# A change to a kernel

A Trainium2 kernel in raw Bass. Each change is traced through the code before it is run; then its result is given, and at the end why.

## The inputs

From the reference program:

~~~python
D_MODEL = 1024
BATCH = 1
SEQ = 256
DEPTH = 1
HEAD_DIM = 64
Q_BLOCK = 128
RMS_EPS = 1e-6
NEG_INF = -1e30
FORCE_SCORE = 1e9
N_BUCKETS = 32
BUCKET_EXACT = 16
BUCKET_MAX_DIST = 2048
A_HEADS = 4
A_CMP_LEN = 32
A_CMP_STRIDE = 16
A_PHI_HIDDEN = 128
A_SEL_BLOCK = 64
A_SEL_TOPK = 16
A_WINDOW = 512
B_GROUPS = ((128, 1), (512, 4), (2048, 16))
B_HEADS_PER_GROUP = 2
B_HEADS = B_HEADS_PER_GROUP * len(B_GROUPS)
C_HEADS = 4
D_HEADS = 4
D_Q_LORA = 256
D_KV_LORA = 128
D_NOPE = 64
D_ROPE = 32
D_VDIM = 64
ROPE_THETA = 10000.0
D_FF = 2816
FFN_CONV_WIDTH = 3
N_BRANCHES = 4
IN_SPLITS = (
    A_HEADS * HEAD_DIM,
    6 * HEAD_DIM,
    3 * A_HEADS,
    3 * B_HEADS * HEAD_DIM,
    3 * C_HEADS * HEAD_DIM,
    C_HEADS,
    D_Q_LORA,
    D_KV_LORA,
    D_ROPE,
)
D_IN = sum(IN_SPLITS)
A_OUT = A_HEADS * HEAD_DIM
B_OUT = B_HEADS_PER_GROUP * HEAD_DIM
C_OUT = C_HEADS * HEAD_DIM
D_OUT = D_HEADS * D_VDIM
DEPTH_2 = 2
CHUNK = 64
N_MEM = 256
EPS = 1e-6
IDX_HEADS = 8
def setup_inputs(seed=0):
    out = dict(first_inputs(seed))
    for name, value in second_inputs(seed + 1).items():
        if name != "x":
            out[name + "_2"] = value
    return out
def setup_inputs(seed=0):
    import zlib
    import numpy as np
    out = dict(_drawn_inputs(seed))
    spreads = {}
    factors = {'mla_q_norm': 3.219,
     'l0_ffn1_norm_2': 7.658,
     'l0_mix_norm_2': 3.895,
     'l0_a_q_norm_2': 8.0,
     'l0_a_k_norm_2': 8.0,
     'l0_idx_k_norm_2': 6.261,
     'l0_b_q_norm_2': 8.0,
     'l0_b_k_norm_2': 8.0,
     'l0_b_lq1_2': 8.0,
     'l0_b_lk1_2': 8.0,
     'l0_b_lq2_2': 21.416,
     'l0_b_subln_2': 8.0,
     'l0_mem_norm_2': 8.0,
     'l0_mem_src_norm_2': 8.0,
     'l0_mem_q_norm_2': 8.0,
     'l0_mem_k_norm_2': 8.0,
     'l0_ffn2_norm_2': 8.0,
     'l1_ffn1_norm_2': 8.0,
     'l1_mix_norm_2': 8.0,
     'l1_c_q_norm_2': 8.0,
     'l1_c_k_norm_2': 8.0,
     'l1_c_rel_bias_2': 4.272,
     'l1_mem_norm_2': 8.0,
     'l1_mem_src_norm_2': 8.0,
     'l1_mem_q_norm_2': 8.0,
     'l1_mem_k_norm_2': 8.0,
     'l1_ffn2_norm_2': 32.293,
     'l0_b_lk2_2': 8.0}
    for name, (base, spread) in spreads.items():
        noise = np.random.default_rng([zlib.crc32(name.encode()), seed]).standard_normal(out[name].shape)
        drawn = base * np.exp(spread * noise) if base else spread * noise
        out[name] = jnp.asarray(drawn.astype(out[name].dtype))
    for name, factor in factors.items():
        out[name] = (out[name] * factor).astype(out[name].dtype)
    return out
~~~

## The kernel

This version passes the check below. Parts that the changes do not touch are left out, as marked.

~~~python
import math
import numpy as np
import concourse.bass as bass
from concourse import mybir
F32 = mybir.dt.float32
F32R = mybir.dt.float32r
ACT = mybir.ActivationFunctionType
ALU = mybir.AluOpType
AX = mybir.AxisListType
P = 128
S = 256
NB = S // P
D = 1024
KT = D // P
DH = 64
FF = 2816
FT = FF // P
# ... lines 18 to 20 left out
HALF = 512
SLOT = 2048
RING = 4
# ... lines 24 to 46 left out
CONST = Columns(ident=P, upto=P, ones=P, causal=S, cmp_mask=30, cmp_valid=2, cos=2 * 16, sin=2 * 16)
TABLE = Columns(hot_rel=TOE, hot_t5=TOE, rel_mask=TOE)
PARAM = Columns(mla_q=2, mla_kv=1, a_q=1, a_k=1, idx_k=1, b_q=1, b_k=1, subln=1, c_q=1, c_k=1,
# ... lines 50 to 53 left out
def constants():
    c = np.zeros((P, CONST.n), np.float32)
    p = np.arange(P)
    CONST(c, "ident")[:] = np.eye(P)
# ... lines 58 to 84 left out
class Matrix:
    def __init__(self, first, count, width):
        self.first, self.count, self.width = first, count, width
        self.per = SLOT // width
        self.slots = -(-count // self.per)
    def slot(self, i):
        return self.first + i // self.per
    def offset(self, i):
        return i % self.per * self.width
# ... lines 94 to 102 left out
def first_in_columns():
# ... lines 104 to 115 left out
    rows = (h64(kv, 3) + h64(kv, 5) + list(range(640, 652)) + list(range(b + 768, b + 1152))
            + list(range(c + 512, c + 768)) + list(range(2572, 2576)) + list(range(2576, 2992)))
    return tiles, rows
# ... lines 119 to 122 left out
def stream_plan():
    plan = [("in_t", 15 * KT, P), ("in_n", 3 * KT, HALF), ("mla", 3, HALF), ("phi", 32, P)]
    for i in range(4):
        plan += [(f"branch{i}", 2 if i == 1 else 4, HALF), (f"gate{i}", 2 * KT, HALF)]
    plan += [("w_o", 2 * KT, HALF), ("up", FT * 2 * KT, P), ("down", 2 * FT, HALF)]
    for layer in range(2):
        plan += [(f"up1_{layer}", FT * 2 * KT, P), (f"down1_{layer}", 2 * FT, HALF)]
        if layer == 0:
            plan += [("even", 7 * KT, HALF), ("even_tail", KT, S), ("even_out", 2 * KT, HALF)]
        else:
            plan += [("odd", 6 * KT, HALF), ("odd_out", 2 * KT, HALF)]
        plan += [(f"wkv{layer}", 2 * KT, HALF), (f"wq{layer}", KT, HALF), (f"wo{layer}", 8, HALF)]
        plan += [(f"up2_{layer}", FT * 2 * KT, P), (f"down2_{layer}", 2 * FT, HALF)]
    out, first = {}, 0
    for name, count, width in plan:
        out[name] = Matrix(first, count, width)
        first += out[name].slots
    return out, first
def pack_stream(x):
    plan, slots = stream_plan()
    out = np.zeros((slots, P, SLOT), np.float32)
    def pairs(g, u):
        g, u = by_chunk(g, P), by_chunk(u, P)
        return [piece for f in range(FT) for piece in g[f * KT:(f + 1) * KT] + u[f * KT:(f + 1) * KT]]
    w_in = x["w_in"][0]
    tiles, rows = first_in_columns()
    pieces = {"in_t": by_chunk(w_in[:, tiles], P), "in_n": by_chunk(w_in[:, rows], HALF)}
    w1 = [x[n][0].reshape(32, DH, P) for n in ("nsa_phi_k_w1", "nsa_phi_v_w1")]
    pieces["phi"] = [np.concatenate([w[i] for w in w1], 0) for i in range(32)]
    pieces["mla"] = by_chunk(x["mla_w_uq"][0], HALF) + by_chunk(x["mla_w_ukv"][0], HALF)
    for i, n in enumerate("abcd"):
# ... lines 154 to 175 left out
    for name, m in plan.items():
        assert len(pieces[name]) == m.count, name
        for i, piece in enumerate(pieces[name]):
            at = m.offset(i)
            out[m.slot(i), :, at:at + piece.shape[1]] = piece
# ... lines 181 to 205 left out
def pack_rows(x):
    first = [x[n][0] for n in ("norm_attn_pre", "norm_ffn_pre", "norm_attn_post", "norm_ffn_post")]
    rest = [x[f"l{layer}_{n}_2"] for layer in range(2)
            for n in ("ffn1_norm", "mix_norm", "mem_src_norm", "mem_norm", "ffn2_norm")]
    return np.stack(first + rest)
# ... lines 211 to 213 left out
NAMES = ["squares_ready", "sums_ready", "means_ready", "roots_ready", "rows_scaled", "tiles_turned",
         "turned_by_act", "turned_by_dve", "highs_ready", "banks_filled", "drained_by_act", "drained_by_dve",
         "gates_ready", "hidden_ready", "convolved", "scores_ready", "logits_ready", "probs_ready",
         "probs_turned", "probs_copied", "out_ready", "out_taken", "inputs_ready", "partial_ready",
# ... lines 218 to 220 left out
        self.engine, self.sem, self.n = engine, sem, 0
    def __call__(self, instruction):
        self.n += 1
        instruction.then_inc(self.sem, 1)
        self.engine.wait_ge(self.sem, self.n)
class Core:
    def __init__(self, nc, stream):
# ... lines 228 to 233 stand in the diff
        raw_at = self.top
        self.raw = t("raw", [P, RING, SLOT])
        self.low = self.over("low", [P, RING, SLOT], F32R, raw_at)
        self.high = t("high", [P, RING, SLOT], F32R)
        self.h = t("h", [P, NB, D])
        self.xh = t("xh", [P, KT, S], F32R)
        self.xl = t("xl", [P, KT, S], F32R)
# ... lines 241 to 248 left out
        self.t = t("t", [P, 24, S])
        self.oh = self.over("oh", [P, KT, S], F32R, turned)
        self.ol = self.over("ol", [P, KT, S], F32R, turned + KT * S * 4)
        xn = self.xn_at = self.top
        self.xn = t("xn", [P, NB, D])
        self.latent_h = self.over("latent_h", [P, 3, S], F32R, xn)
        self.latent_l = self.over("latent_l", [P, 3, S], F32R, xn + 3 * S * 4)
        self.forget = self.over("forget", [P, NB, 4, S], F32, xn)
        self.taken = self.over("taken", [P, NB, S], F32, xn)
        work = self.top
        self.logit = t("logit", [P, 2, 2, S])
        self.prob = t("prob", [P, 2, 2, S])
        self.prob_t = t("prob_t", [P, 2, 4, P])
        self.square = self.over("square", [P, 3, D], F32, work)
        self.bias = t("bias", [P, 16, S])
        self.gain = t("gain", [P, D])
        self.gain2 = t("gain2", [P, D])
        self.const = t("const", [P, CONST.n])
        self.param = t("param", [P, PARAM.n])
        self.stat = t("stat", [P, 80])
        self.nmax = t("nmax", [P, 64])
        self.den = t("den", [P, 64])
        self.rden = t("rden", [P, 64])
        self.small = t("small", [P, 192])
        self.ident = CONST(self.const, "ident")
        self.products = self.u[:, 1, 2600:3368].rearrange("p (b g h d) -> p b g h d", b=NB, g=3, h=2)
        self.bank = [nc.alloc_psum_tensor(f"bank{i}", [P, HALF], F32) for i in range(8)]
        sem = nc.alloc_semaphore
        self.slot_loaded = [sem(f"slot_loaded{i}") for i in range(RING)]
        self.high_split, self.low_split, self.slot_used = sem("high_split"), sem("low_split"), sem("slot_used")
# ... lines 279 to 281 left out
        self.act_next = self.dve_next = 0
        self.loads = 0
    def tile(self, name, shape, dtype=F32):
        size = int(np.prod(shape[1:])) * 4
        out = self.nc.alloc_sbuf_tensor_at(name, shape, dtype, offset=self.top)
        self.top += -(-size // 64) * 64
        assert self.top <= self.limit, (name, self.top, self.limit)
        return out
    def over(self, name, shape, dtype, at):
        return self.nc.alloc_sbuf_tensor_at(name, shape, dtype, offset=at)
    def split_high(self, act, last):
        for n in range(self.act_next, min(last + LEAD, self.slots - 1) + 1):
            act.wait_ge(self.slot_loaded[n % RING], 16 * (n // RING + 1))
            act.activation(self.high[:, n % RING, :], self.raw[:, n % RING, :], ACT.Copy).then_inc(self.high_split, 1)
            self.act_next = n + 1
# ... lines 297 to 302 stand in the diff
    def piece(self, pe, m, i, width=None):
        if i % m.per == 0:
            pe.wait_ge(self.low_split, m.slot(i) + 1)
        at, r = m.offset(i), m.slot(i) % RING
        cut = slice(at, at + (width or m.width))
        return self.high[:, r, cut], self.low[:, r, cut]
    def release(self, instruction, m, i):
        if m.ends_slot(i):
# ... lines 311 to 313 left out
    def wait_output(self, engine, m, i, s, others):
        if m.ends_slot(i):
            engine.wait_ge(self.slot_used, m.slot(i) + 1)
        else:
            engine.wait_ge(s["banks_filled"], others)
def mm3(pe, out, left, right, start, stop):
    (lh, ll), (rh, rl) = left, right
    pe.matmul(out, lh, rh, start=start, stop=False)
    pe.matmul(out, lh, rl, start=False, stop=False)
    return pe.matmul(out, ll, rh, start=False, stop=stop)
def mm(pe, out, left, right, start, stop):
    return pe.matmul(out, left, right, start=start, stop=stop)
class Stage:
    def __init__(self, core):
        self.core = core
# ... lines 329 to 336 left out
class Setup(Stage):
# ... lines 338 to 341 left out
    def gpsimd(self, pool, s):
# ... lines 343 to 347 left out
        pool.dma_start(c.gain[:, :], self.dram["rows"][0:1, :].to_broadcast([P, D])).then_inc(c.loaded, 16)
# ... lines 349 to 354 left out
    def tensor(self, pe, s):
        c = self.core
        pe.wait_ge(c.loaded, 80)
        mm(pe, c.bank[0][0:10, 0:TOE], PARAM(c.param, "rel")[0:32], TABLE(self.table, "hot_rel")[0:32],
           True, True).then_inc(s["out_ready"], 1)
        mm(pe, c.bank[1][0:12, 0:TOE], PARAM(c.param, "t5")[0:32], TABLE(self.table, "hot_t5")[0:32],
# ... lines 361 to 373 left out
class Loads:
    def __init__(self, *pairs):
        self.pairs = pairs
    def start(self, core, pool):
        for dst, src in self.pairs:
            pool.dma_start(dst, src).then_inc(core.loaded, 16)
            core.loads += 1
    def finish(self, core, pool):
        pool.wait_ge(core.loaded, 16 * core.loads)
def spread(rows, wide):
    heads = rows.shape[0]
    return wide[0:heads], bass.AP(tensor=rows.tensor, offset=rows.offset, ap=[[TOE, heads], [0, P], [1, TOE]])
def toeplitz(wide, heads):
    return bass.AP(tensor=wide.tensor, offset=wide.offset + P - 1, ap=[[TOE - 1, P], [P * TOE, heads], [1, S]])
class Turn(Stage):
    def __init__(self, core, segments, groups, loads=None):
# ... lines 390 to 392 left out
        for src, *_ in segments:
            self.at.append(cols)
            cols += src.shape[1]
        self.cols = cols
        assert cols <= 80
        self.by = [("act", "dve") if g[3] == "pair" else (("act",) if i % 2 == 0 else ("dve",))
                   for i, g in enumerate(groups)]
    def drained(self, engine, g):
        return sum(engine in b for b in self.by[:g + 1])
    def gpsimd(self, pool, s):
        if self.loads:
            self.loads.start(self.core, pool)
            self.loads.finish(self.core, pool)
    def tensor(self, pe, s):
        c = self.core
        for g, (need, sources, width, kind, dst, gain) in enumerate(self.groups):
# ... lines 409 to 415 left out
            for j, src in enumerate(sources):
                last = pe.transpose(c.bank[g % 4][0:width, j * P:(j + 1) * P], src, self.core.ident)
            last.then_inc(s["tiles_turned"], 1)
    def scalar(self, act, s):
        c = self.core
        for i, (src, dst, gain, factor) in enumerate(self.segments):
            if i >= 3:
                act.wait_ge(s["sums_ready"], i - 2)
            h, w = src.shape[1], src.shape[2]
            sq = c.square[:, i % 3, 0:h * w].rearrange("p (h w) -> p h w", w=w)
            act.activation(sq, src, ACT.Square).then_inc(s["squares_ready"], 1)
# ... lines 427 to 429 left out
        for g, (need, sources, width, kind, dst, gain) in enumerate(self.groups):
            if "act" not in self.by[g]:
                continue
# ... lines 433 to 435 left out
            if gain is None:
                i = act.activation(out, ps, ACT.Copy)
            else:
                i = act.activation(out, ps, ACT.Copy, scale=gain)
            i.then_inc(s["turned_by_act"], 1)
    def vector(self, dve, s):
        c = self.core
        step = Steps(dve, s["dve_step"])
        for i, (src, dst, gain, factor) in enumerate(self.segments):
            h, w = src.shape[1], src.shape[2]
# ... lines 446 to 450 left out
        for i, (src, dst, gain, factor) in enumerate(self.segments):
            h, w = src.shape[1], src.shape[2]
# ... lines 453 to 456 left out
        if self.segments:
            dve.sem_inc(s["means_ready"], 1)
            dve.wait_ge(s["roots_ready"], 1)
            step(dve.reciprocal(c.stat[:, 0:self.cols], c.stat[:, 0:self.cols]))
        for i, (src, dst, gain, factor) in enumerate(self.segments):
            h, w = src.shape[1], src.shape[2]
            dst = src if dst is None else dst
            r = c.stat[:, self.at[i]:self.at[i] + h]
            if gain is not None:
                m = dve.scalar_tensor_tensor(dst[:, 0, :], src[:, 0, :], r, gain, ALU.mult, ALU.mult)
            elif h == 1:
                m = dve.tensor_scalar(dst[:, 0, :], src[:, 0, :], r, None, ALU.mult)
            else:
                m = dve.tensor_tensor(dst, src, r.unsqueeze(2).to_broadcast([P, h, w]), ALU.mult)
            m.then_inc(s["rows_scaled"], 1)
        for g, (need, sources, width, kind, dst, gain) in enumerate(self.groups):
            if "dve" not in self.by[g]:
                continue
            ps = c.bank[g % 4][0:width, 0:len(sources) * P].rearrange("p (n q) -> p n q", q=P)
            dve.wait_ge(s["tiles_turned"], g + 1)
            if kind == "pair":
                dve.wait_ge(s["turned_by_act"], self.drained("act", g))
                hi = dst[0].bitcast(F32)
                if gain is None:
# ... lines 481 to 483 left out
            elif gain is None:
# ... lines 485 to 488 left out
def norm_turn(core, src, gain, dst_h, dst_l, loads=None, norm=True):
    segments, groups = [], []
    for b in range(NB):
        rows = src[:, b:b + 1, :]
        if norm:
            segments.append((rows, core.xn[:, b:b + 1, :], gain, 1.0))
        rows = core.xn[:, b, :] if norm else src[:, b, :]
# ... lines 496 to 501 left out
    def __init__(self, core, name, tiles, loads=None):
        super().__init__(core)
        self.m, self.tiles, self.loads = core.plan[name], tiles, loads
        self.last = [(t + 1) * KT - 1 for t in range(tiles)]
# ... lines 506 to 534 left out
class Project(Stage):
    def __init__(self, core, x, jobs, loads=None):
# ... lines 537 to 544 left out
    def tensor(self, pe, s):
        c = self.core
        xh, xl = self.x
        for n, (m, i0, kts, width, dst) in enumerate(self.jobs):
# ... lines 549 to 563 left out
        for n, (m, i0, kts, width, dst) in enumerate(self.jobs):
# ... lines 565 to 569 left out
        for n, (m, i0, kts, width, dst) in enumerate(self.jobs):
# ... lines 571 to 573 left out
class Residual(Stage):
    def __init__(self, core, name, x, kts, factor=1.0, gain=None, loads=None):
        super().__init__(core)
        self.m, self.x, self.kts, self.factor, self.gain, self.loads = core.plan[name], x, kts, factor, gain, loads
    def gpsimd(self, pool, s):
        if self.loads:
            self.loads.start(self.core, pool)
            self.loads.finish(self.core, pool)
    def tensor(self, pe, s):
        c, m = self.core, self.m
        xh, xl = self.x
        for k in range(self.kts):
            self.input_wait(pe, s, k)
            for half in range(2):
                i = 2 * k + half
                w = c.piece(pe, m, i)
                for b in range(NB):
                    cut = slice(b * P, (b + 1) * P)
                    last = mm3(pe, c.bank[4 + 2 * b + half][:, :], (xh[:, k, cut], xl[:, k, cut]), w,
# ... lines 593 to 596 left out
    def scalar(self, act, s):
        c = self.core
        c.split_high(act, self.m.slot(self.m.count - 1))
        if self.gain is None:
            return
        act.wait_ge(c.slot_used, self.m.slot(self.m.count - 1) + 1)
# ... lines 603 to 608 left out
    def vector(self, dve, s):
        c = self.core
        c.split_low(dve, self.m.slot(self.m.count - 1))
        step = Steps(dve, s["dve_step"])
        dve.wait_ge(c.slot_used, self.m.slot(self.m.count - 1) + 1)
        if self.gain is not None:
# ... lines 615 to 621 left out
        for b in range(NB):
            for half in range(2):
                ps = c.bank[4 + 2 * b + half][:, :]
                cut = slice(half * HALF, (half + 1) * HALF)
                if self.gain is None:
# ... lines 627 to 631 left out
class Ffn(Residual):
    def __init__(self, core, up, down, factor=1.0, gain=None, conv=False, loads=None):
        super().__init__(core, down, (core.hh, core.hl), FT, factor, gain, loads)
        self.up, self.conv = core.plan[up], conv
    def tensor(self, pe, s):
        c = self.core
        for f in range(FT):
            if f >= 4:
                pe.wait_ge(s["hidden_ready"], f - 3)
            for part in range(2):
                for k in range(KT):
                    i = (2 * f + part) * KT + k
                    last = mm3(pe, c.bank[f % 4][:, part * S:(part + 1) * S], c.piece(pe, self.up, i),
                               (c.xh[:, k, :], c.xl[:, k, :]), k == 0, k == KT - 1)
# ... lines 646 to 649 left out
    def buffers(self, f):
        c = self.core
        gate, value = c.square[:, 0, (f % 2) * HALF:(f % 2) * HALF + S], c.square[:, 0, (f % 2) * HALF + S:(f % 2 + 1) * HALF]
        return gate, value, c.square[:, 1, (f % 2) * S:(f % 2 + 1) * S], c.square[:, 2, (f % 2) * S:(f % 2 + 1) * S]
    def scalar(self, act, s):
        c = self.core
        w = PARAM(c.param, "conv_w").rearrange("p (j f) -> p j f", j=3)
        bias = PARAM(c.param, "conv_b")
        for f in range(FT):
            c.split_high(act, self.up.first + f)
            ps = c.bank[f % 4]
            gate, value, silu, product = self.buffers(f)
            act.wait_ge(c.slot_used, self.up.first + f + 1)
            if f >= 2:
                act.wait_ge(s["gates_ready"], f - 1)
            if self.conv:
                act.activation(gate, ps[:, 0:S], ACT.Identity, bias=bias[:, f:f + 1], scale=w[:, 2, f:f + 1])
                act.activation(value, ps[:, S:HALF], ACT.Identity, bias=bias[:, FT + f:FT + f + 1],
                               scale=w[:, 2, FT + f:FT + f + 1]).then_inc(s["partial_ready"], 1)
# ... lines 669 to 675 left out
    def vector(self, dve, s):
# ... lines 677 to 679 left out
        for f in range(FT):
            c.split_low(dve, self.up.first + f)
            ps = c.bank[f % 4]
            gate, value, silu, product = self.buffers(f)
            if self.conv:
                dve.wait_ge(s["partial_ready"], f + 1)
                for j in (1, 0):
                    back = 2 - j
                    for part, buf, col in ((0, gate, f), (1, value, FT + f)):
                        i = dve.scalar_tensor_tensor(buf[:, back:S], ps[:, part * S:(part + 1) * S - back],
                                                     w[:, j, col:col + 1], buf[:, back:S], ALU.mult, ALU.add)
                        if j == 1 or part == 0:
# ... lines 692 to 698 left out
            dve.tensor_tensor(product, silu, value if self.conv else ps[:, S:HALF], ALU.mult)\
# ... lines 700 to 704 left out
class Merge(Stage):
    TILES = ((0, 1), (2,), (3, 4), (5, 6))
    def tensor(self, pe, s):
        c = self.core
        for n in range(4):
            branch, gate = c.plan[f"branch{n}"], c.plan[f"gate{n}"]
# ... lines 711 to 713 left out
            for half in range(2):
                for j, k in enumerate(kts):
                    i = half * len(kts) + j
                    w = c.piece(pe, branch, i)
                    for b in range(NB):
                        cut = slice(b * P, (b + 1) * P)
                        last = mm3(pe, c.bank[4 + 2 * half + b][:, :], (c.oh[:, k, cut], c.ol[:, k, cut]), w,
                                   j == 0, j == len(kts) - 1)
                    c.release(last, branch, i)
            for half in range(2):
                for k in range(KT):
                    i = half * KT + k
                    w = c.piece(pe, gate, i)
                    for b in range(NB):
                        cut = slice(b * P, (b + 1) * P)
                        last = mm3(pe, c.bank[2 * half + b][:, :], (c.xh[:, k, cut], c.xl[:, k, cut]), w,
                                   k == 0, k == KT - 1)
                    c.release(last, gate, i)
    def scalar(self, act, s):
        c = self.core
        for n in range(4):
            gate = c.plan[f"gate{n}"]
            for half in range(2):
                c.split_high(act, gate.first + 2 * half + 1)
                act.wait_ge(c.slot_used, gate.first + 2 * half + 2)
# ... lines 739 to 744 left out
    def vector(self, dve, s):
        c = self.core
        step = Steps(dve, s["dve_step"])
        for n in range(4):
            gate = c.plan[f"gate{n}"]
            for half in range(2):
                c.split_low(dve, gate.first + 2 * half + 1)
# ... lines 752 to 762 left out
class Unit:
    def __init__(self, q, k, v, parts, scale, dv, finish, cols, bias=None, minus=False, extra=None):
        self.q, self.k, self.v, self.parts, self.scale, self.dv = q, k, v, parts, scale, dv
        self.finish, self.cols, self.bias, self.minus, self.extra = finish, cols, bias, minus, extra
        self.n, self.nk = len(q), sum(parts)
class Attention(Stage):
    def __init__(self, core, units, before=None, loads=None):
        super().__init__(core)
        self.units, self.before, self.loads = units, before, loads
    def gpsimd(self, pool, s):
        if self.loads:
            self.loads.start(self.core, pool)
            self.loads.finish(self.core, pool)
    def scores(self, i):
        u = self.units[i]
        return self.core.bank[i % 2][:, :].rearrange("p (n k) -> p n k", n=2)[:, 0:u.n, 0:u.nk]
    def tensor(self, pe, s):
        c, units = self.core, self.units
        def score(i):
            u = units[i]
            if i >= 2:
                pe.wait_ge(s["logits_ready" if units[i - 2].bias is not None else "probs_ready"], i - 1)
            ps = self.scores(i)
            for j in range(u.n):
                last = mm(pe, ps[:, j, :], u.q[j], u.k[j], True, True)
            last.then_inc(s["scores_ready"], 1)
        score(0)
        score(1)
        for i, u in enumerate(units):
            pe.wait_ge(s["probs_ready"], i + 1)
            if i >= 2:
                pe.wait_ge(s["probs_copied"], i - 1)
            for j in range(u.n):
                for t, size in enumerate(u.parts):
                    at = (j * len(u.parts) + t) * P
                    last = pe.transpose(c.bank[2 + i % 2][0:size, at:at + P],
                                        c.prob[:, i % 2, j, t * P:t * P + size], c.ident)
            last.then_inc(s["probs_turned"], 1)
            if i + 2 < len(units):
                score(i + 2)
            pe.wait_ge(s["probs_copied"], i + 1)
            if i >= 2:
                pe.wait_ge(s["out_taken"], i - 1)
            for j in range(u.n):
                for t, size in enumerate(u.parts):
                    last = mm(pe, c.bank[4 + i % 2][:, j * u.dv:(j + 1) * u.dv],
                              c.prob_t[0:size, i % 2, j * len(u.parts) + t, :], u.v[j][t],
                              t == 0, t == len(u.parts) - 1)
            last.then_inc(s["out_ready"], 1)
    def scalar(self, act, s):
        c, units = self.core, self.units
        c.split_high(act, -LEAD)
        def exp(i):
            u = units[i]
            act.wait_ge(s["logits_ready"], i + 1)
            if i >= 2:
                act.wait_ge(s["probs_turned"], i - 1)
            for j in range(u.n):
                src, scale = (c.logit[:, i % 2, j, 0:u.nk], 1.0) if u.bias is not None else (self.scores(i)[:, j, :], u.scale)
                col = u.cols.start + j * (u.cols.step or 1)
                last = act.activation(c.prob[:, i % 2, j, 0:u.nk], src, ACT.Exp, bias=c.nmax[:, col:col + 1],
                                      scale=scale, accum_out=c.den[:, col:col + 1])
            last.then_inc(s["probs_ready"], 1)
        exp(0)
        for i, u in enumerate(units):
            if i + 1 < len(units):
                exp(i + 1)
            act.wait_ge(s["probs_turned"], i + 1)
            if i >= 2:
                act.wait_ge(s["out_ready"], i - 1)
            size, tiles = u.parts[0], u.n * len(u.parts)
            act.activation(c.prob_t[0:size, i % 2, 0:tiles, :],
                           c.bank[2 + i % 2][0:size, 0:tiles * P].rearrange("p (n q) -> p n q", q=P),
                           ACT.Copy).then_inc(s["probs_copied"], 1)
    def vector(self, dve, s):
        c, units = self.core, self.units
        step = Steps(dve, s["dve_step"])
        def logits(i):
            u = units[i]
            dve.wait_ge(s["scores_ready"], i + 1)
            if i >= 2:
                dve.wait_ge(s["probs_ready"], i - 1)
            ps = self.scores(i)
            if u.bias is None:
                step(dve.tensor_reduce(c.nmax[:, u.cols], ps, AX.X, ALU.max, negate=True))
                dve.tensor_scalar(c.nmax[:, u.cols], c.nmax[:, u.cols], u.scale, None, ALU.mult)\
                   .then_inc(s["logits_ready"], 1)
                return
            t = c.logit[:, i % 2, 0:u.n, 0:u.nk]
            step(dve.scalar_tensor_tensor(t, ps, u.scale, u.bias, ALU.mult, ALU.subtract if u.minus else ALU.add))
            if u.extra is not None:
                step(dve.tensor_tensor(t, t, u.extra, ALU.add))
            dve.tensor_reduce(c.nmax[:, u.cols], t, AX.X, ALU.max, negate=True).then_inc(s["logits_ready"], 1)
        logits(0)
        for i, u in enumerate(units):
            if i + 1 < len(units):
                logits(i + 1)
            dve.wait_ge(s["out_ready"], i + 1)
            if i:
                dve.wait_ge(s["out_taken"], i)
            ps = c.bank[4 + i % 2][:, 0:u.n * u.dv].rearrange("p (n d) -> p n d", n=u.n)
            u.finish(dve, step, u, ps).then_inc(s["out_taken"], 1)
def scaled(core, dst, factor=None, add=False):
    def finish(dve, step, u, ps):
        r = core.rden[:, u.cols]
        step(dve.reciprocal(r, core.den[:, u.cols]))
        if factor is not None:
            step(dve.tensor_tensor(r, r, factor, ALU.mult))
        if not add:
            return dve.tensor_tensor(dst, ps, r.unsqueeze(2).to_broadcast([P, u.n, u.dv]), ALU.mult)
        for j in range(u.n):
            col = u.cols.start + j * (u.cols.step or 1)
            last = dve.scalar_tensor_tensor(dst[:, j, :], ps[:, j, :], core.rden[:, col:col + 1], dst[:, j, :],
                                            ALU.mult, ALU.add)
        return last
    return finish
def kept(core, dst):
    return lambda dve, step, u, ps: dve.tensor_copy(dst, ps)
class Compress(Stage):
    def __init__(self, core):
        super().__init__(core)
        c = core
        self.m = c.plan["phi"]
        free = c.u[:, 0, 2600:3720]
        self.x = free[:, 0:512].rearrange("p (l c) -> p l c", c=16)
        self.xh = c.over("blocks_h", [P, 32, 16], F32R, c.xn_at)
        self.xl = c.over("blocks_l", [P, 32, 16], F32R, c.xn_at + 512 * 4)
# ... lines 890 to 892 left out
        self.lf = free[:, 560:568].rearrange("p (b h) -> p b h", b=NB)
        self.t1 = free[:, 576:584].rearrange("p (b h) -> p b h", b=NB)
        self.t2 = free[:, 592:600].rearrange("p (b h) -> p b h", b=NB)
        self.cq = free[:, 608:616].rearrange("p (b h) -> p b h", b=NB)
        self.spread = c.square[:, 0, :].rearrange("p (b h q) -> p b h q", b=NB, h=4)
        self.gates = core.small[:, 96:96 + 24].rearrange("p (b g) -> p b g", b=NB)
        self.cmp_gates = core.small[:, 128:136].rearrange("p (b h) -> p b h", b=NB)
    def tensor(self, pe, s):
# ... lines 901 to 909 stand in the diff
        upto, ones = CONST(c.const, "upto"), CONST(c.const, "ones")
        mm(pe, c.bank[2][:, 0:4], upto, self.lf[:, 0, :], True, True)
        mm(pe, c.bank[2][:, 4:8], ones, self.lf[:, 0, :], True, False)
        mm(pe, c.bank[2][:, 4:8], upto, self.lf[:, 1, :], False, True).then_inc(s["scores_ready"], 1)
        for h in range(4):
            ps = c.bank[3 + h // 2][:, (h % 2) * S:(h % 2 + 1) * S]
            mm(pe, ps[:, 0:P], self.spread[:, 0, h, :], upto, True, True)
            mm(pe, ps[:, P:S], self.spread[:, 0, h, :], ones, True, False)
            last = mm(pe, ps[:, P:S], self.spread[:, 1, h, :], upto, False, True)
        last.then_inc(s["scores_ready"], 1)
        pe.wait_ge(s["gates_ready"], 1)
        mm(pe, c.bank[5][:, 0:16], PARAM(c.param, "w2k"), self.g[:, 0, :], True, True)
        mm(pe, c.bank[6][0:16, 0:DH], self.g[:, 1, :], PARAM(c.param, "w2v"), True, True).then_inc(s["out_ready"], 1)
    def scalar(self, act, s):
        c = self.core
        act.wait_ge(s["convolved"], 1)
        act.activation(self.xh[:, :, :], self.x, ACT.Copy).then_inc(s["highs_ready"], 1)
        c.split_high(act, self.m.first + self.m.slots - 1)
# ... lines 928 to 930 left out
        step(act.activation(self.t2, self.t2, ACT.Exp, scale=-1.0))
        act.activation(self.t2, self.t2, ACT.Ln, bias=1.0).then_inc(s["means_ready"], 1)
# ... lines 933 to 935 left out
        act.wait_ge(c.slot_used, self.m.first + self.m.slots)
        act.activation(self.g[:, 0, :], c.bank[0][:, 0:16], ACT.Gelu_apprx_tanh)
        act.activation(self.g[:, 1, :], c.bank[1][:, 0:16], ACT.Gelu_apprx_tanh).then_inc(s["gates_ready"], 1)
    def vector(self, dve, s):
# ... lines 940 to 944 left out
        for part in range(2):
            cut = slice(16 * part, 16 * part + 16)
            last = dve.tensor_tensor(self.x[:, cut, 0:15], tok[:, :, part:part + 15],
# ... lines 948 to 950 left out
        dve.tensor_tensor(self.xl[:, :, :], self.x, self.xh[:, :, :].bitcast(F32), ALU.subtract)\
           .then_inc(s["inputs_ready"], 1)
        bias = PARAM(c.param, "f_bias")
        for b in range(NB):
            last = dve.tensor_tensor(self.t1[:, b, :], c.u[:, b, 780:784], bias, ALU.add)
        last.then_inc(s["sums_ready"], 1)
        c.split_low(dve, self.m.first + self.m.slots - 1)
# ... lines 958 to 969 left out
        for b in range(NB):
            nk = (b + 1) * P
            for h in range(4):
                ps = c.bank[3 + h // 2][:, (h % 2) * S:(h % 2) * S + nk]
                dve.scalar_tensor_tensor(c.forget[:, b, h, 0:nk], ps, self.cq[:, b, h:h + 1], causal[:, S - nk:S],
# ... lines 975 to 1004 left out
class Dilated(Stage):
    def __init__(self, core, kept_products, base):
# ... lines 1007 to 1010 left out
        self.nm, self.den = shape(c.nmax[:, cut]), shape(c.den[:, cut])
# ... lines 1012 to 1016 left out
    def scalar(self, act, s):
        act.wait_ge(s["inputs_ready"], 1)
        for b in range(NB):
            last = act.activation(self.e[:, b], self.e[:, b], ACT.Exp)
        last.then_inc(s["probs_ready"], 1)
    def vector(self, dve, s):
# ... lines 1023 to 1029 left out
        dve.wait_ge(s["probs_ready"], 1)
# ... lines 1031 to 1048 left out
class Select(Stage):
    def __init__(self, core, q, k, weights):
# ... lines 1051 to 1054 left out
        self.score = c.square[:, 1, 0:HALF].rearrange("p (b k) -> p b k", b=NB)
        self.best = c.square[:, 1, HALF:HALF + 16].rearrange("p (b k) -> p b k", b=NB)
        self.w = c.square[:, 2, 0:16].rearrange("p (b h) -> p b h", b=NB)
        self.units = [(b, pair) for b in range(NB) for pair in ((0, 2), (1, 3), (4, 6), (5, 7))]
    def tensor(self, pe, s):
        c = self.core
        for i, (b, pair) in enumerate(self.units):
            nk = (b + 1) * P
            if i >= 2:
                pe.wait_ge(s["probs_ready"], i - 1)
            for j, h in enumerate(pair):
                last = mm(pe, c.bank[i % 2][:, j * S:j * S + nk], self.q(h)[:, b * P:(b + 1) * P],
                          self.k(h)[:, 0:nk], True, True)
            last.then_inc(s["scores_ready"], 1)
    def scalar(self, act, s):
        c = self.core
        for i, (b, pair) in enumerate(self.units):
            nk = (b + 1) * P
# ... lines 1073 to 1075 left out
            ps = c.bank[i % 2][:, :].rearrange("p (j k) -> p j k", j=2)[:, :, 0:nk]
            act.activation(self.relu[:, i % 2, :, 0:nk], ps, ACT.Relu, scale=DH ** -0.5)\
               .then_inc(s["probs_ready"], 1)
    def vector(self, dve, s):
# ... lines 1080 to 1083 left out
        for i, (b, pair) in enumerate(self.units):
            nk = (b + 1) * P
            dve.wait_ge(s["probs_ready"], i + 1)
            for j, h in enumerate(pair):
                r, score, w = self.relu[:, i % 2, j, 0:nk], self.score[:, b, 0:nk], self.w[:, b, h:h + 1]
                if i % 4 == 0 and j == 0:
                    step(dve.tensor_scalar(score, r, w, None, ALU.mult))
                else:
                    m = dve.scalar_tensor_tensor(score, r, w, score, ALU.mult, ALU.add)
# ... lines 1093 to 1096 left out
        for b in range(NB):
            nk = (b + 1) * P
            score = self.score[:, b, 0:nk]
            step(dve.memset(score[0:DH, nk - DH:nk], NEG))
# ... lines 1101 to 1104 left out
class Lambda(Stage):
    def vector(self, dve, s):
# ... lines 1107 to 1113 left out
        dve.wait_ge(s["probs_ready"], 1)
# ... lines 1115 to 1118 left out
    def scalar(self, act, s):
        c = self.core
        act.wait_ge(s["sums_ready"], 1)
        act.activation(c.small[:, 146:148], c.small[:, 144:146], ACT.Exp).then_inc(s["probs_ready"], 1)
# ... lines 1123 to 1138 left out
def first_units(c, compress):
    units = []
    rel = c.bias
    pairs = ((0, 2), (1, 3))
    for b in range(NB):
        nk, parts = (b + 1) * P, [P] * (b + 1)
        keys, qs = slice(0, nk), block_cut(b)
        for pair in pairs:
            q = [half(c.t, h, qs) for h in pair]
            rows = slice((pair[0] % 2) * DH, (pair[0] % 2 + 1) * DH)
# ... lines 1149 to 1162 left out
    for b in range(NB):
        nk, parts = (b + 1) * P, [P] * (b + 1)
# ... lines 1165 to 1175 left out
    for b in range(NB):
        nk, parts = (b + 1) * P, [P] * (b + 1)
# ... lines 1178 to 1198 left out
def memory_stages(c, layer, dram, next_gain):
# ... lines 1200 to 1210 left out
    for b in range(NB):
        for n, at in enumerate((0, D)):
            rows = u[:, b, at:at + HALF]
# ... lines 1214 to 1216 left out
    units = []
# ... lines 1218 to 1240 left out
def first_mixer(c, dram):
# ... lines 1242 to 1251 left out
    for b in range(NB):
        q, kv = u[:, b, 784:1040], u[:, b, 1040:1168]
        segments += [(q.unsqueeze(1), None, None, 1.0), (kv.unsqueeze(1), None, None, 1.0)]
        for tile, rows, g in ((0, q[:, 0:P], "mla_q"), (1, q[:, P:2 * P], "mla_q"), (2, kv, "mla_kv")):
            col = PARAM(c.param, g)[:, tile % 2:tile % 2 + 1]
# ... lines 1257 to 1271 left out
    units, base = first_units(c, compress)
# ... lines 1273 to 1276 left out
def even_mixer(c, dram):
# ... lines 1278 to 1283 left out
    for b in range(NB):
# ... lines 1285 to 1287 left out
        for at, tiles, t0, gain, need in ((0, 4, 0, "a_q", 1), (512, 4, 4, "a_k", 1), (1024, 4, 8, None, 1),
                                          (3584, 1, 12, "idx_k", 2), (1536, 4, 13, "b_q", 3), (2048, 4, 17, "b_k", 3)):
            col = PARAM(c.param, gain) if gain else None
# ... lines 1291 to 1294 left out
    units = []
    for b in range(NB):
        nk, parts = (b + 1) * P, [P] * (b + 1)
# ... lines 1298 to 1305 left out
        for pair in ((0, 1), (2, 3)):
            for part in range(2):
                at, heads = 2 * len(units), slice(pair[0], pair[0] + 2)
                rows = slice(part * DH, (part + 1) * DH)
# ... lines 1310 to 1318 left out
def odd_mixer(c, dram):
# ... lines 1320 to 1323 left out
    for b in range(NB):
        for n, gain in enumerate(("c_q", "c_k")):
            rows = u[:, b, n * D:(n + 1) * D]
# ... lines 1327 to 1329 left out
    units = []
    for b in range(NB):
        nk, parts = (b + 1) * P, [P] * (b + 1)
# ... lines 1333 to 1362 left out
        after = [(g2, row("l1_ffn1")), (c.bias[:, 0:16, :], toeplitz(dram["band_wide"], 16))] if layer == 0 else []
# ... lines 1364 to 1368 left out
def program(nc, dram, out):
    core = Core(nc, dram["stream"])
# ... lines 1371 to 1374 left out
    def meet(engine, n):
        engine.drain().then_inc(core.stage_done, 1)
        engine.wait_ge(core.stage_done, 4 * (n + 1))
        engine.nop(nofuse=True)
    with nc.Block() as block:
# ... lines 1380 to 1403 left out
        def _(sp):
            for n in range(core.act_next):
                if n >= RING:
                    sp.wait_ge(core.slot_used, n - RING + 1)
                sp.dma_start(core.raw[:, n % RING, :], core.stream[n]).then_inc(core.slot_loaded[n % RING], 16)
# ... lines 1409 to 1427 left out
~~~

## The check

Each version is built for the chip and then run in the instruction-level simulator with its race detector on. The run must end, and the outputs must be finite and agree with the reference within bounds. A version can fail by a data race, a semaphore race, a deadlock, NaN or inf, wrong values, a read of memory that it has not written, or a refusal by the build. The simulator fills memory that was never written with NaN and refuses most reads of bytes that still belong to an earlier tile.

## Change 1, to the kernel above

~~~diff
--- before.py
+++ after.py
@@ -228,6 +228,8 @@
         self.nc = nc
         self.plan, self.slots = stream_plan()
         self.stream = stream
+        phi = self.plan["phi"]
+        self.unsplit = range(phi.first, phi.first + phi.slots)
         self.top = -(-nc.sbuf_base // 64) * 64
         self.limit = nc.sbuf_usable_end
         t = self.tile
@@ -297,6 +299,10 @@
     def split_low(self, dve, last):
         for n in range(self.dve_next, min(last + LEAD, self.slots - 1) + 1):
             dve.wait_ge(self.high_split, n + 1)
+            if n in self.unsplit:
+                dve.sem_inc(self.low_split, 1)
+                self.dve_next = n + 1
+                continue
             dve.tensor_tensor(self.low[:, n % RING, :], self.raw[:, n % RING, :],
                               self.high[:, n % RING, :].bitcast(F32), ALU.subtract).then_inc(self.low_split, 1)
             self.dve_next = n + 1
@@ -901,9 +907,10 @@
         c = self.core
         pe.wait_ge(s["inputs_ready"], 1)
         for l in range(32):
-            wh, wl = c.piece(pe, self.m, l)
+            c.piece(pe, self.m, l)
+            w = c.raw[:, self.m.slot(l) % RING, self.m.offset(l):self.m.offset(l) + P]
             for part, rows in ((0, slice(0, DH)), (1, slice(DH, P))):
-                last = mm3(pe, c.bank[part][:, 0:16], (wh[rows], wl[rows]), (self.xh[rows, l, :], self.xl[rows, l, :]),
+                last = mm(pe, c.bank[part][:, 0:16], w[rows], self.x[rows, l, :],
                            l == 0, l == 31)
             c.release(last, self.m, l)
         pe.wait_ge(s["partial_ready"], 1)
~~~

### Trace

1. Hunks in order.
 - `Core.__init__`: adds `self.unsplit = range(phi.first, phi.first + phi.slots)`, a Python range with no memory.
 - `split_low`: for those slots the DVE subtraction into `low` is dropped. `dve.sem_inc(self.low_split, 1)` replaces its completion increment.
 - `Compress.tensor`: 64 `mm` calls on F32 `raw` and `self.x` replace `mm3` on high and low parts. The outputs stay banks 0 and 1, columns 0:16.

2. Which slots? Slots hold 2048 columns. `in_t` has 120 pieces at 16 per slot, so slots 0-7. `in_n` has 24 at 4, so 8-13. `mla` has 3 at 4, so slot 14. `phi` has 32 at 16, so 15 and 16. `branch0` begins at 17. `unsplit` is therefore {15, 16}.

3. Does `raw` still hold the weights? `low` is laid at `raw_at`, so the subtraction used to overwrite `raw` in place. For slots 15 and 16 it is skipped, leaving the DMA bytes in ring places 3 and 0. For l = 0, slot 15, offset 0; l = 15, offset 1920; l = 16, slot 16, offset 0; l = 31, offset 1920, ending at 2048. The slices stay in bounds.

4. Is the DMA write ordered before the PE read? `c.piece` still executes its wait: `low_split` >= 16 at l = 0 and >= 17 at l = 16. DVE first waits `high_split` >= n+1, which ACT raises after `slot_loaded`. Slot 19 reloads place 3 only after `slot_used` >= 16, released by the last matmul of l = 15. ACT's read of slot 15 ended before `high_split` reached 16. That chain holds.

5. Operands: `w[rows]` is [64,128] F32 and `self.x[rows, l, :]` is [64,16], on matching partitions 0-63 or 64-127. Both are SBUF, the output is one bank each, and other `mm` calls already use F32 operands. Each bank has start at l = 0 and stop at l = 31. PE matmuls complete in order, so releasing on part 1 covers part 0.

6. Is `self.x` ready? PE waits `inputs_ready`, raised by the DVE subtraction whose input is the whole of `self.x`. ACT also reads it whole after `convolved`. Some lines that fill `x` are left out, but the printed full-width readers were already consuming every column. Direct fp32 products should agree with the split products within rounding.

7. What does the new increment say about its DVE neighbour? For slot 14 DVE issues `tensor_tensor(...).then_inc(self.low_split, 1)`, firing on completion. Then comes `wait_ge(self.high_split, 16)`, then the bare `sem_inc`. The Trainium skill's PSUM page separates engine instructions from sequencer-only ones, semaphore operations included: the sequencer waits for earlier instructions to be dispatched, not completed. An increment there is not a completion signal.

8. Can `high_split` >= 16 close that gap? It proves ACT finished slot 15, whose load needs `slot_used` >= 12. Neither depends on slot 14's subtraction finishing. Suppose 14 subtractions are done and slot 14's is in flight: the bare increment takes `low_split` from 14 to 15.

9. Does something else order the two? The stage boundary's `drain()` would, if 14 and 15 were split in different stages. The value of `LEAD` and the lines of `Project` are left out. With `LEAD` at 1, `in_n` could end at slot 14; with 2 or 3, both slots fall in one stage's run-ahead. A four-place ring permits up to three. No wait on `low_split` or on slot 14's completion is printed between them in `split_low`. By contrast, the passing `Steps` waits for completion explicitly.

10. Slots 15 to 17: two bare increments issue in order, and slot 17's subtraction issues after them, so its completion cannot precede them. PE's waits for 16 and 17 need every earlier increment. Only the 14-to-15 boundary is exposed.

11. Weighing: addresses, operands, reloads and arithmetic close. The remaining fault is `low_split` being raised by two unordered kinds of increment, so a PE wait on it can be met by either. The semaphore ambiguity would be met before the resulting data race on `low`. The doubt lies in `LEAD` and the unseen stage boundary. The forecast is a semaphore race.

Verdict before the run: it fails with a semaphore race (chance of passing: 36 in 100).

### Result

The version failed with a semaphore race.

~~~text
SemaphoreRace: DVE (I-13414) increments semaphore 105:low_split from 15 to 16 and is not ordered after PE (I-601)'s wait for it >= 13, which can be met by DVE (I-13406) (incremented it to 13) and also by this update: on hardware the wait may pass after either.
~~~

## Trying a fix

Step 7 found it. I-13414 is slot 15's bare `sem_inc` (15 to 16); I-13406 is slot 12's subtraction, whose increment PE's I-601 counts for 13. The repair must order each bare increment after all earlier subtractions' completions; waiting for `low_split` >= n in that branch does so.

~~~diff
--- before.py
+++ after.py
@@ -301,4 +301,5 @@
             dve.wait_ge(self.high_split, n + 1)
             if n in self.unsplit:
+                dve.wait_ge(self.low_split, n)
                 dve.sem_inc(self.low_split, 1)
                 self.dve_next = n + 1
~~~

At slot 15 DVE waits for 15, at slot 16 for 16, so both bare increments follow every increment that an earlier PE wait counts. Slot 17's subtraction is issued after them. No deadlock enters: the n increments waited for come from DVE instructions already issued. Counts and memory stay the same. The remaining risk is a hidden fault in the direct F32 reads of `raw` or `self.x`, whose ordering chain looks closed. Chance of passing: 88 in 100.

The patched version passed the check.

The run confirms that the patched version passes the whole check, direct F32 reads included, though it was not run on a chip. The patch cures the fault: `dve.wait_ge(self.low_split, n)` holds each bare increment until all n earlier ones have landed. It gives up only DVE's issuing ahead past that wait at slots 15 and 16, and the two subtractions stay skipped. The "must" in the try is too strong: a bare increment ordered after the PE waits that it could meet would also be safe. Another mend is to put the increment on a drain, as `engine.drain().then_inc(core.stage_done, 1)` does in `meet`, because a drain waits for the engine to go idle.

## Why change 1 failed

The PSUM page of the Trainium skill supplies the rule: semaphore ops are sequencer instructions, and the sequencer waits only until earlier engine instructions are dispatched. Before the change, every printed `low_split` increment was attached to a `tensor_tensor` completion on strict-FIFO DVE. With the change, slot 15's bare increment can take `low_split` from 12 to 13 while the subtractions of slots 12 to 14 are still outstanding, and so meet PE's wait for 13. On hardware the values could be wrong (not run): PE could read `low` bytes still holding raw weights, because `low` lies at `raw_at`.

The trace in hindsight. The forecast was right. Step 7 decided it, with the dispatch-versus-completion rule. Step 8 took the 14-to-15 case, but the reported wait is for 13.

Step 10 is false in one place. "Only the 14-to-15 boundary is exposed": slot 15's load needs only `slot_used` >= 12, so the waits for 13 and 14 are exposed.

Step 9 left `LEAD` and the stage boundary open. The result settles that no boundary orders slot 15's increment after PE's wait for 13. The further data race on `low` was never reported by a run; the wait in the patched version removes its cause.

To carry over. When an increment attached to an engine instruction becomes a bare semaphore op on the same counter, check whether earlier engine work can still be outstanding, and use the ring's reload wait to find the earliest consumer wait exposed.
